# A change to a kernel

A Trainium2 kernel in Tile. Each change is traced through the code before it is run; then its result is given, and at the end why.

## The inputs

From the reference program:

~~~python
D_MODEL = 1024
BATCH = 1
SEQ = 1024
DEPTH = 1
POOL_WINDOWS = (2, 4, 8, 16)
N_POOL_GROUPS = len(POOL_WINDOWS)
POOL_WIDTH = D_MODEL
POOL_GROUP = POOL_WIDTH // N_POOL_GROUPS
HEAD_DIM = 64
N_Q_HEADS = D_MODEL // HEAD_DIM
N_KV_HEADS = 2
GQA_GROUP = N_Q_HEADS // N_KV_HEADS
WINDOW = 128
BLOCK = 128
ROPE_DIM = HEAD_DIM // 4
ROPE_THETA = 500000.0
Q_WIDTH = N_Q_HEADS * HEAD_DIM
KV_WIDTH = N_KV_HEADS * HEAD_DIM
D_FF = 2816
CONV_WIDTH = 3
EPS = 1e-6
IN_WIDTH = POOL_WIDTH + Q_WIDTH + 2 * KV_WIDTH + 2 * D_MODEL
DEPTH_2 = 2
CTX_LEN = 256
GRID_W = 64
Q_BLOCK = 128
ROPE_THETA_2 = 10000.0
NORM_EPS = 1e-6
N_MIXERS = 2
GQA_HEADS = 16
GQA_KV_HEADS = 4
GQA_GROUP_2 = GQA_HEADS // GQA_KV_HEADS
GQA_HEAD_DIM = 64
GQA_WIDTH = GQA_HEADS * GQA_HEAD_DIM
GQA_KV_WIDTH = GQA_KV_HEADS * GQA_HEAD_DIM
GQA_IN_COLS = 2 * GQA_KV_WIDTH + 2 * GQA_WIDTH
GQA_CTX_COLS = 2 * GQA_KV_WIDTH
MLA_HEADS = 16
MLA_NOPE = 64
MLA_ROPE = 32
MLA_V = 64
MLA_Q_LORA = 384
def setup_inputs(seed=0):
    out = dict(first_inputs(seed))
    for name, value in second_inputs(seed + 1).items():
        if name != "x":
            out[name + "_2"] = value
    return out
def setup_inputs(seed=0):
    import zlib
    import numpy as np
    out = dict(_drawn_inputs(seed))
    spreads = {}
    factors = {'b_gate': 2.956,
     'q_norm': 8.0,
     'k_norm': 8.0,
     'sinks': 8.0,
     'conv_b': 4.179,
     'ctx_2': 8.0,
     'c_ctx_2': 4.734,
     'l0_b_mod_2': 8.0,
     'l0_norm_2': 8.0,
     'l0_q_norm_2': 8.0,
     'l0_k_norm_2': 8.0,
     'l1_b_mod_2': 8.0,
     'l1_norm_2': 8.0,
     'l1_kv_a_norm_2': 8.0,
     'l1_q_a_norm_2': 8.0,
     'l1_w_q_b_2': 5.495,
     'l1_q_norm_2': 8.0,
     'l1_k_nope_norm_2': 8.0,
     'l1_k_rope_norm_2': 8.0}
    for name, (base, spread) in spreads.items():
        noise = np.random.default_rng([zlib.crc32(name.encode()), seed]).standard_normal(out[name].shape)
        drawn = base * np.exp(spread * noise) if base else spread * noise
        out[name] = __import__('jax').numpy.asarray(drawn.astype(out[name].dtype))
    for name, factor in factors.items():
        out[name] = (out[name] * factor).astype(out[name].dtype)
    return out
~~~

## The kernel

This version passes the check below. Parts that the changes do not touch are left out, as marked.

~~~python
from contextlib import ExitStack, nullcontext
import concourse.bass as bass
import concourse.tile as tile
from concourse import mybir
from concourse.masks import make_identity
F32 = mybir.dt.float32
F32R = mybir.dt.float32r
BF16 = mybir.dt.bfloat16
I32 = mybir.dt.int32
AF = mybir.ActivationFunctionType
ALU = mybir.AluOpType
AX = mybir.AxisListType
PSUM = bass.MemoryType.PSUM
DRAM = bass.MemoryType.DRAM
P = 128
D = 1024
S = 1024
L = 256
KD = D // P
EPS = 1e-6
NEG = -1.0e30
FF = 2816
# ... lines 23 to 31 stand in the diff
    ("n2", 8), ("cw", 132), ("cb", 44), ("l0n", 8), ("l0b", 24), ("l1n", 8), ("l1b", 24),
]
# ... lines 34 to 39 left out
class Unit:
    def __init__(self):
        self.pts = {}
class Kernel:
    def __init__(self, ctx, tc, I, out, dbg=None):
        self.ctx, self.tc, self.nc, self.I, self.out = ctx, tc, tc.nc, I, out
# ... lines 46 to 49 left out
        self.qsbufs, self.qdbufs = 4, 1
        self.nw = self.wlo = 0
        self.pin = None
    def pri(self, key):
        n = CFG[2]["pri"].get(key)
        return self.tc.high_priority(n) if n else nullcontext()
    def t(self, pool, tag, shape, dt, bufs):
        self.n += 1
        return pool.tile(list(shape), dt, tag=tag, name=f"{tag}_{self.n}", bufs=bufs)
    def w2(self, tag, bufs, n=512, dt=F32):
        return self.t(self.B, tag, (P, n), dt, bufs)
    def sm(self, n, dt=F32):
        return self.t(self.SM, f"sm{n}", (P, n), dt, 24 if n <= 8 else 8)
    def ps(self, tag, dt=F32, shape=(P, 512)):
        return self.t(self.G, tag, shape, dt, self.gbufs[tag])
    def dram(self, name, shape, dt=F32):
        return self.DR.tile(list(shape), dt, tag=name, name=name, bufs=1)
# ... lines 67 to 69 left out
    def store(self, dst, src, key):
        queue = self.nc.gpsimd if key in CFG[2]["sq"] else self.nc.sync
        queue.dma_start(dst, src)
# ... lines 73 to 75 left out
    def split(self, hi, lo, src):
        self.nc.scalar.copy(hi, src)
        self.nc.vector.tensor_tensor(lo, src, hi.bitcast(F32), op=ALU.subtract)
    def high(self, e, hi, src):
        if e == "A":
            self.nc.scalar.copy(hi, src)
        else:
            self.engine(e).tensor_scalar(hi, src, 1.0, 1.0, ALU.mult, ALU.mult)
    def engine(self, e):
        return self.nc.gpsimd if e == "P" else self.nc.vector
    def load_w(self, src, n, tag="w"):
        with self.pri("w"):
            return self.load_w_(src, n, tag)
    def load_w_(self, src, n, tag="w"):
# ... lines 90 to 92 left out
        raw = self.t(pool, tag + "r", (P, size), F32, nr)
        hi = self.t(pool, tag + "h", (P, size), F32R, nh)
        lo = self.t(pool, tag + "l", (P, size), F32R, nh)
# ... lines 96 to 98 left out
        eng = nc.gpsimd if self.wlo and self.nw % self.wlo == 0 else nc.vector
        eng.tensor_tensor(lo[:, :n], raw[:, :n], hi[:, :n].bitcast(F32), op=ALU.subtract)
        return hi, lo
    def load_wk(self, src, K, width, tag="w"):
        per = self.wb[tag][0] // width
        out = []
        for k0 in range(0, K, per):
# ... lines 106 to 116 left out
    def proj_fm(self, w, x, evac, order, K=KD, tag="GF", wtag="w"):
# ... lines 118 to 124 left out
    def rsqrt(self, src, n, mult, post=1.0):
        with self.pri("r"):
            return self.rsqrt_(src, n, mult, post)
    def rsqrt_(self, src, n, mult, post=1.0):
# ... lines 129 to 174 left out
        rb = self.w2("nacc", 1)[:, :n]
        nc.scalar.copy(rb, pb[:, :n])
        return rb
    def norm_apply(self, rb, xs, n, outs, scale, shift=None, step=512, spare=()):
        with self.pri("a"):
            return self.norm_apply_(rb, xs, n, outs, scale, shift, step, spare)
    def norm_apply_(self, rb, xs, n, outs, scale, shift=None, step=512, spare=()):
        nc = self.nc
        tag, bufs = self.nh
# ... lines 184 to 207 left out
        nc, tc, ctx = self.nc, self.tc, self.ctx
# ... lines 209 to 227 left out
    def transpose_blocks(self, src, dst, tag, evac="act"):
# ... lines 229 to 243 left out
        nc, I = self.nc, self.I
# ... lines 245 to 278 left out
    def head_norm(self, ps, nh, d, post, tag="q"):
        nc = self.nc
        sq = self.w2(tag + "d", self.qdbufs)[:, :nh * d]
# ... lines 282 to 301 left out
        for a0, a1 in ((0, 8), (8, 0)):
# ... lines 303 to 309 left out
    def block1(self):
        nc, tc, I = self.nc, self.tc, self.I
# ... lines 312 to 316 left out
        self.KV = op("KV")
# ... lines 318 to 320 left out
        self.T = op("T1", "right")
        self.G = es.enter_context(tc.tile_pool(name="G1", bufs=1, space=PSUM, reuse_waits="tile"))
        self.mask = self.KV.tile([P, 2, 256], F32, name="mask")
        self.load(self.mask, I["c_mask"])
        self.invcount = self.KV.tile([P, 4, 16], F32, name="invcount")
# ... lines 326 to 332 stand in the diff
            self.load(x, I["xT"][k, :, c * 512:c * 512 + 512])
            return x
# ... lines 335 to 338 left out
        def make_h(rb, xs):
            H = [(self.t(self.H, "h", (P, 512), F32R, 16), self.t(self.H, "h", (P, 512), F32R, 16))
                 for _ in range(KD)]
            self.norm_apply(rb, xs, 512, lambda k: H[k], lambda k: self.so["n1"][:, k:k + 1], step=CFG[2]["step"],
                            spare=CFG[2]["spare"])
# ... lines 344 to 346 left out
        H = make_h(self.norm_stats(lambda k: X[k], 512, "GX"), lambda k: X[k])
        self.rope_tables_b1()
        for c in range(2):
# ... lines 350 to 355 left out
            gates = iter(())
# ... lines 357 to 365 left out
            ahead(0)
            ahead(1)
# ... lines 368 to 374 stand in the diff
                    back = self.window_front(ch, 4 * c + t, q1[:, 4 * j:4 * j + 4], K[ch // 2], V[ch // 2])
                    while pend:
                        pend.pop()()
                    self.advance(fills, CFG[2]["fill"][c][i])
                    pend.append(lambda back=back, bt=bt, t=t: back(bt, t))
                ahead(i + 2)
                if u == 1:
                    gates = self.attn_gate(c, ch, xfm, bt)
                if c == 0 and i == CFG[2]["stats"]:
                    rb = self.norm_stats(lambda k: x_load(k, 1), 512, "GX")
# ... lines 385 to 387 left out
            if c == 0:
# ... lines 389 to 393 left out
                H = make_h(rb, xs)
# ... lines 395 to 399 left out
    def advance(self, gens, n):
        while gens and n:
            try:
                next(gens[0])
                n -= 1
            except StopIteration:
                gens.pop(0)
# ... lines 407 to 436 left out
        nc, I = self.nc, self.I
# ... lines 438 to 464 left out
        nc, tc, I = self.nc, self.tc, self.I
# ... lines 466 to 468 left out
        T = op("T2", "right")
# ... lines 470 to 515 left out
        for ci, kk in enumerate(FF_CHUNKS):
# ... lines 517 to 532 left out
    def keys_b1(self, c, xtm, K, V):
        nc = self.nc
        w = self.load_wk(self.I["w_kv"], KD, 256, "v")
        for t0 in (4 * c, 4 * c + 2):
            ps_t = self.ps("GQ")
            self.pair_tm(ps_t, xtm, w, t0, 256)
            pv = ps_t.rearrange("p (t c) -> p t c", t=2)
            kc = self.w2("qb", 2)[:, :256]
            nc.scalar.copy(kc.rearrange("p (t c) -> p t c", t=2), pv[:, :, 0:128])
            kn = self.head_norm(kc, 4, 64, 1.0)
            kg = self.partial_rope_b1(kn, self.so["b1k"], t0, 2)
            src = kg.rearrange("p (h j) -> p h j", h=4).unsqueeze(2).to_broadcast([P, 4, 2, 64])
            hl = self.t(self.T, "qs", (P, 2, 4, 2, 64), F32R, 2)
            self.split(hl[:, 0], hl[:, 1], src)
            for kv in range(2):
                for part in range(2):
                    self.transpose_blocks(
# ... lines 550 to 556 stand in the diff
        qn = self.head_norm(ps_t, 8, 64, 0.125)
        qg = self.partial_rope_b1(qn, self.so["b1q"], t0, 4)
        hl = self.t(self.T, "qs", (P, 8, 2, 64), F32R, 2)
        self.split(hl[:, :, 0, :], hl[:, :, 1, :], qg.rearrange("p (h j) -> p h j", h=8))
        def rest():
            q1 = self.t(self.T, "q1", (P, 8, P), F32R, 2)
            self.transpose_blocks([hl[:, i].rearrange("p a j -> p (a j)") for i in range(8)],
                                  [q1[:, 0:4].rearrange("p a j -> p (a j)"),
                                   q1[:, 4:8].rearrange("p a j -> p (a j)")], "GX")
            return q1
        return rest
    def pool_branch(self, c, g, xfm, carry, before):
        nc, I = self.nc, self.I
        win = WINDOWS[g]
        ph, us, sums, tps = [], [], [], []
# ... lines 572 to 583 left out
        def window_sums(j):
            cur = us[j]
            sh = 1
            while sh < win:
                nx = self.t(self.T, "u", (P, 528), F32, 4)
                lo = 2 * sh - 1
# ... lines 590 to 604 left out
        def gate(j):
            def ev_g(m, _, ps):
                tp = self.w2("tp", 4)
# ... lines 608 to 632 left out
        yield
    def attn_gate(self, c, g, xfm, bt):
        nc = self.nc
        tas = []
        def evac(m, _, ps):
            ta = self.w2("tp", 4)
            nc.scalar.activation(ta, ps, AF.Tanh, bias=self.bg2[:, 8 + m:9 + m], scale=0.5)
            tas.append(ta)
        for j in range(2):
# ... lines 642 to 650 stand in the diff
    def window_front(self, ch, n, q1, K, V):
        with self.pri("wf"):
            return self.window_front_(ch, n, q1, K, V)
    def window_front_(self, ch, n, q1, K, V):
        nc = self.nc
        k0 = max(n - 1, 0)
        mk = self.mask[:, 0 if n else 1]
        p = self.t(self.T, "p", (P, 4, 256), F32, 2)
        for hp in range(2):
# ... lines 660 to 675 left out
        sums = self.sm(4)
        for h in range(4):
            nc.scalar.activation(p[:, h], p[:, h], AF.Exp, bias=nm2[:, h:h + 1], accum_out=sums[:, h:h + 1])
        tot = self.sm(4)
        nc.vector.tensor_tensor(tot, sums, es2, op=ALU.add)
        rs = self.sm(4)
        nc.vector.reciprocal(rs, tot)
        kts = (0, 1) if n else (0,)
        w = P * len(kts)
        for h in range(4):
            nc.gpsimd.tensor_scalar(p[:, h, :w], p[:, h, :w], rs[:, h:h + 1], 1.0, ALU.mult, ALU.mult)
# ... lines 687 to 710 stand in the diff
            return self.scores_rest_(u)
    def scores_rest_(self, u):
        nc = self.nc
        np_ = len(u.qs[0])
# ... lines 715 to 721 stand in the diff
        u.s2 = [None, None]
        u.p = [None, None]
    def scores_main(self, u, j):
        with self.pri("s"):
            return self.scores_main_(u, j)
    def scores_main_(self, u, j):
        nc = self.nc
        np_ = len(u.qs[0])
        s2 = self.ps("S2", shape=(P, 1024))
# ... lines 731 to 737 stand in the diff
        nm = self.sm(1)
# ... lines 739 to 741 left out
    def exp_rest(self, u, j):
        with self.pri("e"):
            return self.exp_rest_(u, j)
    def exp_rest_(self, u, j):
        u.p[j] = self.t(self.T, "p", (P, 1280), F32, self.pbufs)
# ... lines 747 to 754 left out
    def attn_sums(self):
        sums = self.t(self.T, "sums", (P, 2, 16), F32, 2)
# ... lines 757 to 766 left out
    def attn_finish(self, sums, order, o, y):
        nc = self.nc
        tot = self.sm(16)
        nc.vector.tensor_tensor(tot, sums[:, 0], sums[:, 1], op=ALU.add)
        rs = self.sm(16)
        nc.vector.reciprocal(rs, tot)
        hl = self.t(self.T, "rhl", (P, 2, 2, 4, 2), F32R, 1)
        src = rs.rearrange(order, a=2, i=2)
        nc.vector.tensor_scalar(hl[:, :, 0], src, 0.5, None, ALU.mult)
        nc.vector.scalar_tensor_tensor(hl[:, :, 1], src, 0.5, hl[:, :, 0].bitcast(F32), ALU.mult, ALU.subtract)
        yield
        pt = self.ps("GX", F32R)
        for i in range(2):
            nc.tensor.transpose(pt[0:16, i * P:(i + 1) * P], hl[:, i].rearrange("p b m a -> p (b m a)"), self.identr)
        rt = self.t(self.T, "rt", (16, 2, P), F32R, 1)
        nc.scalar.copy(rt, pt[0:16, 0:256].bitcast(F32).rearrange("p (i j) -> p i j", i=2))
        yield
        for i in range(2):
            pb = self.ps("GX")
            for m in range(4):
                nc.tensor.matmul(pb[:, m * P:(m + 1) * P], lhsT=self.sel[:, m].rearrange("c a d -> c (a d)"),
                                 rhs=rt[:, i], start=True, stop=True)
            cs = slice(512 * i, 512 * i + 512)
            nc.vector.tensor_tensor(o[:, cs], pb, o[:, cs], op=ALU.mult)
            yield
            yield from y(i, o[:, cs])
    def probs(self, u, k0, kk, js):
        with self.pri("p"):
# ... lines 795 to 847 stand in the diff
            elif o == "er" and u:
                self.exp_rest(u, 0)
# ... lines 850 to 877 stand in the diff
            q = [u] + q[:3]
            self.attn_step(*q, fill)
        for _ in range(3):
            q = [None] + q[:3]
            self.attn_step(*q, fill)
# ... lines 883 to 905 left out
    def h_tiles(self, pool, tag, n, bufs):
        out = []
        for _ in range(KD):
            hl = self.t(pool, tag, (P, 2, n), F32R, bufs)
            out.append((hl[:, 0], hl[:, 1]))
# ... lines 911 to 914 left out
    def l0_proj(self, H0, hc, make_h1, pools):
        nc, I = self.nc, self.I
# ... lines 917 to 923 stand in the diff
        def keys(x, w, t0, ctx):
            ps = self.ps("GQ")
            self.pair_tm(ps, x, w, t0, 256)
            kn = self.head_norm(ps, 8, 64, 1.0)
            kv = kn.rearrange("p (t h d) -> p t h d", t=2, h=4)
            if ctx:
                kg = self.w2("qa", 2).rearrange("p (t h d) -> p t h d", t=2, h=4)
                nc.gpsimd.tensor_tensor(kg.rearrange("p t h d -> p (t h) d"), kv.rearrange("p t h d -> p (t h) d"),
                                        self.so["l0k"].unsqueeze(1).to_broadcast([P, 8, 64]), op=ALU.mult)
            else:
                kg = self.axial_rope(kv, kc, ks, t0, 4, 64, "qa")
            src = kg.rearrange("p t h d -> p (t h) d")
            hls = []
            hi = self.t(self.T, "qs", (P, 8, 2, 64), F32R, self.qsbufs)
            lo = self.t(self.T, "qs", (P, 8, 2, 64), F32R, self.qsbufs)
            srcb = src.unsqueeze(2).to_broadcast([P, 8, 2, 64])
            self.split(hi, lo, srcb)
            def rest():
                for g in range(4):
                    for part, hl in enumerate((hi, lo)):
                        dst = self.Kc[g][:, part] if ctx else self.K[g][part][:, t0 * P:(t0 + 2) * P]
                        self.transpose_blocks([hl[:, t * 4 + g].rearrange("p a j -> p (a j)") for t in range(2)],
                                              [dst], "GX")
            lag.append(rest)
        def values(x, w, t0, ctx):
            ps = self.ps("GQ")
# ... lines 950 to 956 stand in the diff
                self.pair_tm(ps, x, w, t0, 256)
                qn = self.head_norm(ps, 8, 64, 0.125)
                qv = qn.rearrange("p (t h d) -> p t h d", t=2, h=4)
                if ctx:
# ... lines 961 to 979 left out
        def tm(units):
            w = self.load_wk(src(chunks[0][0]), KD, 256, "v")
            for i, (_, f) in enumerate(chunks):
                for j, (x, t0, ctx) in enumerate(units):
                    if j == len(units) - 1 and i + 1 < len(chunks):
                        nxt = self.load_wk(src(chunks[i + 1][0]), KD, 256, "v")
# ... lines 986 to 991 left out
        def gate(c, H, fill=lambda: None):
# ... lines 993 to 1018 left out
    def l0_ctx(self, Y):
# ... lines 1020 to 1022 left out
        def front(i):
            m, t = units[i]
            g, hp = m // 2, m % 2
# ... lines 1026 to 1028 left out
            ps = self.ps("GQ").rearrange("p (j k) -> p j k", j=2)
# ... lines 1030 to 1044 left out
        def turn(i):
            p = st[i]
            tp = self.ps("GQ")
            for k in range(2):
# ... lines 1049 to 1075 stand in the diff
                nc.gpsimd.tensor_tensor(gs, gs, self.co, op=ALU.mult)
                self.split(*Y[m], gs)
# ... lines 1078 to 1085 left out
    def l0_attn(self):
        nc, I = self.nc, self.I
        def units():
            for qt in range(8):
                gs = self.t(self.T, "gs", (P, S), F32, 1)
# ... lines 1091 to 1094 left out
                o = self.t(self.T, "oo", (P, S), F32, 2)
                sums = self.attn_sums()
                if qt in (0, 4):
                    Y = [self.t(self.YP, "y", (P, 2, 512), F32R, 8) for _ in range(8)]
                for g in range(4):
                    q1 = self.t(self.T, "q1", (P, 4, P), F32R, 3)
                    nc.gpsimd.dma_start(q1, self.q_d[qt, g].rearrange("p (h j) -> p h j", h=4))
                    for hp in range(2):
# ... lines 1103 to 1121 stand in the diff
                                v = v.rearrange("p (m j) -> p m j", m=4)
# ... lines 1123 to 1130 stand in the diff
                                self.advance(fills, 1)
                            fills.append(self.attn_finish(sums, "p (i m a) -> p i m a", o, y))
                            if qt == 3:
                                fills.append(self.l0_out(0, lambda k, _: (Y[k][:, 0], Y[k][:, 1]), y_x, pin=pins[0]))
                            elif qt == 7:
                                self.Y = Y
                        u.back = back
                        yield u
# ... lines 1139 to 1143 left out
    def l0_out(self, c, y, x_tile, tag="GX", wtag="w", pin=None):
        nc, I = self.nc, self.I
# ... lines 1146 to 1163 left out
    def l1_proj(self, H0, hc, make_h1, right, tabs):
        nc, I = self.nc, self.I
        self.KVN = [self.t(right, f"kvn{u}", (P, 4, 256), F32R, 1) for u in range(5)]
        self.KR = self.t(right, "kr", (P, S + L), F32R, 1)
        qn_tiles = {}
        qc, qs, kc, ks = tabs
# ... lines 1170 to 1174 left out
                ps = self.ps("GQ")[:, 0:288]
# ... lines 1176 to 1212 left out
                ps = self.ps("GQ")[:, 0:384]
# ... lines 1214 to 1231 left out
                ps = self.ps("GQ")[:, 0:384]
# ... lines 1233 to 1253 left out
        def gate(c, H):
            def evac(m, _, ps):
                th = self.w2("qc", 1)
                nc.scalar.activation(th, ps, AF.Tanh, scale=0.5)
                gs = self.w2("gs", 2)
# ... lines 1259 to 1263 left out
        def half(c, H, extra):
# ... lines 1265 to 1274 left out
            for ch in range(4):
                self.advance(g, CFG[2]["gates"][c][2 * ch])
                w = self.load_wk(I["l1_w_qb"][ch], 3, 384, "v")
                for t0 in (4 * c, 4 * c + 2):
                    queries(ch, w, t0)
                    if t0 == 4 * c:
                        self.advance(g, CFG[2]["gates"][c][2 * ch + 1])
            self.advance(g, 9)
        half(0, H0, [])
        H1 = make_h1()
        half(1, H1, [(view(hc), 0, True)])
# ... lines 1286 to 1292 stand in the diff
        for u in range(5):
            ps = self.ps("GX")
            kvn = self.KVN[u]
            for i in range(2):
# ... lines 1297 to 1311 stand in the diff
        yield
        def split_k(us):
# ... lines 1314 to 1323 stand in the diff
            for u, hl in hls:
                pt = self.ps("GX", F32R)
                for h in range(2):
                    for t in range(2):
                        nc.tensor.transpose(pt[:, (2 * h + t) * P:(2 * h + t + 1) * P],
                                            hl[:, 2 * t + h].rearrange("p a d -> p (a d)"), self.identr)
                nc.scalar.copy(K2[:, :, u * 256:(u + 1) * 256], pt.bitcast(F32).rearrange("p (h j) -> p h j", h=2))
        hls = []
        for u in range(8):
# ... lines 1333 to 1336 left out
            yield
        self.heads[hp] = (K2, V2, [])
    def l1_queries(self, hp, h):
        nc = self.nc
# ... lines 1341 to 1347 stand in the diff
            qnp = qf[:, ts, 0:64].unsqueeze(2).to_broadcast([P, 4, 2, 64])
            qr = qf[:, ts, 64:96].unsqueeze(2).to_broadcast([P, 4, 2, 32])
            s1 = self.t(self.T, "s1", (P, 4, 2, 64), F32R, 2)
# ... lines 1351 to 1358 stand in the diff
            ts = slice(4 * half, 4 * half + 4)
            for i, s in enumerate(parts[half]):
                v = s.rearrange("p t a d -> p t (a d)") if i < 2 else s.rearrange("p t a b d -> p t (a b d)")
                self.transpose_blocks([v[:, t] for t in range(4)], [qq[i][:, ts]], "GX")
                if half == 1 and i == 2:
                    self.heads[hp][2].append(qq)
                yield
    def l1_attn(self):
        nc = self.nc
        self.heads = {}
# ... lines 1369 to 1414 stand in the diff
    def l1_out(self):
        nc, I = self.nc, self.I
        Y = {}
        for k in range(KD):
            for c in range(2):
                yf = self.w2("yf", 3)
                self.load(yf, self.y1_d[k, :, c * 512:c * 512 + 512])
# ... lines 1422 to 1433 left out
def build(tc, I, out, dbg=None, stage=9):
    with ExitStack() as ctx:
        kk = Kernel(ctx, tc, I, out, dbg)
        pool = lambda name, side=None, **kw: tc.tile_pool(name=name, bufs=1, side=side, reuse_waits="tile", **kw)
        e_w = ExitStack()
        kk.S1 = e_w.enter_context(pool("S1", "right"))
        kk.setup()
        kk.W = e_w.enter_context(pool("W", "right"))
        kk.x2_d = kk.dram("x2_d", [KD, P, S])
        kk.wlo = CFG[2]["wlo"][0]
        kk.block1()
        e_x, e_h, e_g, e_b = ExitStack(), ExitStack(), ExitStack(), ExitStack()
        kk.G = e_g.enter_context(pool("G2", space=PSUM))
        kk.gbufs = {"GF": 2, "GV": 2, "GD": 2, "GN": 2}
        kk.B = e_b.enter_context(pool("B2", "right"))
        kk.XP = e_x.enter_context(pool("X", "right"))
        kk.X1 = [kk.t(kk.XP, f"x1_{k}", (P, S), F32, 1) for k in range(KD)]
        hp = e_h.enter_context(pool("H2"))
        kk.H2 = [(kk.t(hp, f"h{k}", (P, S), F32R, 1), kk.t(hp, f"l{k}", (P, S), F32R, 1)) for k in range(KD)]
        kk.wlo = CFG[2]["wlo"][1]
        kk.out_b1()
        kk.wlo = CFG[2]["wlo"][2]
# ... lines 1456 to 1458 left out
        hp = e_hl.enter_context(pool("H3"))
# ... lines 1460 to 1463 left out
        kk.HP = hp
# ... lines 1465 to 1476 left out
        kk.B = e_b.enter_context(pool("B3"))
        kk.q_d = kk.dram("q_d", [10, 4, P, 512])
        kk.g_d = kk.dram("g_d", [8, P, S + L])
        kk.x3_d = kk.dram("x3_d", [KD, P, S])
        kk.c1_d = kk.dram("c1_d", [KD, P, L])
        e_g, e_kv, e_p = ExitStack(), ExitStack(), ExitStack()
        kk.G = e_g.enter_context(pool("G3", space=PSUM))
        kk.gbufs = {"GQ": 3, "GF": 2, "GX": 2, "GN": 1}
        right = e_kv.enter_context(pool("KV0", "right"))
        kk.SP = e_p.enter_context(pool("S2P"))
        kk.load_small(kk.SP, "small2", SMALL2)
        kk.l0_tabs = {}
        kk.WV = e_p.enter_context(pool("WV2"))
        kk.wb["v"] = CFG[2]["wv2"]
        kk.nsq = 1
        kk.T = e_p.enter_context(pool("T3"))
# ... lines 1493 to 1504 left out
        kk.wlo = CFG[2]["wlo"][3]
# ... lines 1506 to 1511 left out
        kk.W = e_w.enter_context(pool("W2"))
        kk.wb["w"] = CFG[2]["w2"]
        kk.YP = e_y.enter_context(pool("Y4"))
        kk.G = e_g.enter_context(pool("G4", space=PSUM))
        kk.gbufs = {"S2": 2, "SR": 1, "GX": 3}
        kk.T = e_p.enter_context(pool("T4"))
        kk.attn_cfg(CFG[0])
        kk.wlo = CFG[2]["wlo"][4]
# ... lines 1520 to 1523 left out
        kk.qt_d = kk.dram("qt_d", [4, 8, P, 384])
        kk.g1_d = kk.dram("g1_d", [8, P, S])
        kk.y1_d = kk.dram("y1_d", [8, P, S])
        e_g, e_kv, e_p = ExitStack(), ExitStack(), ExitStack()
        kk.G = e_g.enter_context(pool("G5", space=PSUM))
        kk.gbufs = {"GQ": 3, "GF": 2, "GX": 2, "GN": 1}
        kk.nsq = 2
        right = e_kv.enter_context(pool("KV1", "right"))
        kk.B = e_p.enter_context(pool("B5", "right"))
        hp = e_p.enter_context(pool("H5", "right"))
# ... lines 1534 to 1539 left out
        def make_h(c):
            H = kk.h_tiles(hp, "h", 512, 8)
# ... lines 1542 to 1552 left out
        kk.WV = e_p.enter_context(pool("WV3"))
        kk.SP = e_p.enter_context(pool("S3P"))
# ... lines 1555 to 1558 left out
        kk.T = e_p.enter_context(pool("T5"))
# ... lines 1560 to 1563 left out
        kk.wlo = CFG[2]["wlo"][5]
# ... lines 1565 to 1569 left out
        kk.W = e_w.enter_context(pool("W3"))
        kk.wb["w"] = (512, 1, 1)
        kk.G = e_g.enter_context(pool("G6", space=PSUM))
        kk.gbufs = {"S2": 2, "SR": 1, "GX": 3}
        kk.T = e_p.enter_context(pool("T6"))
        kk.attn_cfg(CFG[1])
        kk.wlo = CFG[2]["wlo"][6]
# ... lines 1577 to 1582 left out
        kk.W = e_w.enter_context(pool("W4"))
# ... lines 1584 to 1683 left out
~~~

## The check

Each version is built for the chip and then run in the instruction-level simulator with its race detector on. The run must end, and the outputs must be finite and agree with the reference within bounds. A version can fail by a data race, a semaphore race, a deadlock, NaN or inf, wrong values, a read of memory that it has not written, or a refusal by the build. The simulator fills memory that was never written with NaN and refuses most reads of bytes that still belong to an earlier tile. Tile gives a tile its slot at its first write; tiles of one tag take their slots in the order in which the code first writes them, while other ready work may be reordered; a deadlock over slots is found when the kernel is built.

## Change 1, to the kernel above

~~~diff
--- before.py
+++ after.py
@@ -23,9 +23,9 @@
 NFF = FF // P
 FF_CHUNKS = (4, 4, 4, 4, 3, 3)
 WINDOWS = (2, 4, 8, 16)
-CFG = [dict(order="er w4 a0 sr f a1 f w8 e0 e1 b0 f b1 m0 m1 c v0 f", how="DRRRP", raw=4, p=5, pt=7, eng="DDP", nx=0),
-       dict(order="f er e0 w4 e1 a0 a1 f b0 sr f m0 b1 f c w8 v0 m1", how="PDRRR", raw=4, p=3, pt=8, eng="DPPADPPD", nx=0),
-       dict(step=512, spare=(1, 4, 7), stats=5, ctx=2, out=3, wlo=(3, 2, 4, 3, 3, 3, 0, 4), pri={}, pin=3, hold=(), fill=((2,) * 8, (2,) * 8), gates=((1, 1, 1, 1, 0, 1, 3, 1), (1,) * 8), eng0="APDADDDD", wv3=(1024, 2, 4), wv2=(512, 4, 6), w0=(512, 3, 4), wv1=(512, 2, 4), w4=(512, 3, 4), w2=(512, 2, 4), sq=("qt", "y1", "q"))]
+CFG = [dict(order="er w0 a0 sr f a1 f e0 e1 b0 f b1 m0 m1 c f", how="ADAAD", p=5, pt=11, eng="PP"),
+       dict(order="f er e0 w0 e1 a0 a1 f b0 sr f m0 b1 f c f m1", how="ADAAD", p=3, pt=11, eng="PPPP"),
+       dict(step=512, spare=(1, 4, 7), stats=5, ctx=2, out=3, wlo=(3, 2, 4, 3, 3, 3, 0, 4), pri={}, pin=3, hold=(), fill=((2,) * 8, (2,) * 8), gates=((1, 1, 1, 1, 0, 1, 3, 1), (1,) * 8), eng0="DAPD", wv3=(1024, 2, 4), wv2=(512, 4, 6), w0=(512, 3, 4), wv1=(512, 2, 4), w4=(512, 3, 4), w2=(512, 2, 4), sq=("qt", "y1", "q"))]
 RSQRT_MAGIC = float(0x5F1FFFF9)
 SMALL1 = [
     ("n1", 8), ("b1q", 64), ("b1k", 64), ("sink", 16), ("bgate", 16), ("pscale", 8),
@@ -326,7 +326,7 @@
         self.load(self.invcount, I["c_inv"])
         self.y_d = self.dram("y_d", [KD, P, S])
         K = [[self.t(self.KV, f"K{kv}{p}", (P, S), F32R, 1) for p in range(2)] for kv in range(2)]
-        V = [self.t(self.KV, f"V{kv}", (P, 8, P), F32R, 1) for kv in range(2)]
+        V = [self.t(self.KV, f"V{kv}", (P, 8, 64), F32, 1) for kv in range(2)]
         carry = [self.t(self.KV, f"uc{m}", (P, 16), F32, 1) for m in range(8)]
         def x_load(k, c, tag="x"):
             x = self.w2(tag, 2)
@@ -368,7 +368,7 @@
             for i, (ch, u) in enumerate(units):
                 q1 = stage.pop(i)()
                 if u == 0:
-                    bt = [self.t(self.T, "bt", (P, 512), F32, 3) for _ in range(2)]
+                    bt = self.t(self.T, "bt", (P, 2, 512), F32, 2)
                     fills.append(self.pool_branch(c, ch, xfm, carry, gates))
                 for j in range(2):
                     t = 2 * u + j
@@ -550,7 +550,7 @@
                         [hl[:, part, t * 2 + kv].rearrange("p a j -> p (a j)") for t in range(2)],
                         [K[kv][part][:, t0 * P:(t0 + 2) * P]], "GX")
                 vs = pv[:, :, 128 + kv * 64:192 + kv * 64]
-                self.split(V[kv][:, t0:t0 + 2, 0:64], V[kv][:, t0:t0 + 2, 64:128], vs)
+                nc.scalar.copy(V[kv][:, t0:t0 + 2], vs)
     def queries_b1(self, xtm, w, t0):
         ps_t = self.ps("GQ")
         self.pair_tm(ps_t, xtm, w, t0, 256)
@@ -642,9 +642,9 @@
             self.proj_fm(lambda m: self.I["w_g"][8 + m], xfm, evac, [(2 * g + j, (0,))])
             yield
         for j in range(2):
-            nc.vector.scalar_tensor_tensor(bt[j], tas[j], 1.0, bt[j], ALU.add, ALU.mult)
+            nc.vector.scalar_tensor_tensor(bt[:, j], tas[j], 1.0, bt[:, j], ALU.add, ALU.mult)
             y = self.yy[2 * g + j]
-            nc.vector.scalar_tensor_tensor(y, bt[j], 0.5, y, ALU.mult, ALU.add)
+            nc.vector.scalar_tensor_tensor(y, bt[:, j], 0.5, y, ALU.mult, ALU.add)
             queue = nc.gpsimd if g == 3 else nc.sync
             queue.dma_start(self.y_d[2 * g + j, :, c * 512:c * 512 + 512], y)
         yield
@@ -687,24 +687,16 @@
         def back(bt, blk):
             po = self.ps("GO")
             order = (0, 2, 1, 3)
-            nmm = 2 * len(kts)
-            i = 0
             for kt in kts:
                 tp = self.ps("GX")
                 for j, h in enumerate(order):
                     nc.tensor.transpose(tp[:, j * P:(j + 1) * P], p[:, h, kt * P:(kt + 1) * P], self.ident)
-                hl = self.t(self.T, "pt", (P, 2, 512), F32R, 2)
-                self.split(hl[:, 0], hl[:, 1], tp)
-                for part in range(2):
-                    nc.tensor.matmul(po, lhsT=V[:, k0 + kt], rhs=hl[:, part], start=i == 0, stop=i == nmm - 1)
-                    i += 1
-            t = self.w2("ot", 1)
-            nc.scalar.copy(t[0:64, :], po[64:128, :])
-            for m in range(2):
-                for half in range(2):
-                    col = slice(half * 256 + m * P, half * 256 + (m + 1) * P)
-                    nc.vector.tensor_tensor(bt[m][half * 64:half * 64 + 64, blk * P:(blk + 1) * P],
-                                            po[0:64, col], t[0:64, col], op=ALU.add)
+                pt = self.t(self.T, "pt", (P, 512), F32, 3)
+                nc.scalar.copy(pt, tp)
+                for a in range(2):
+                    nc.tensor.matmul(po[64 * a:64 * a + 64, 0:256], lhsT=V[:, k0 + kt],
+                                     rhs=pt[:, 256 * a:256 * a + 256], start=kt == 0, stop=kt == kts[-1])
+            nc.vector.tensor_copy(bt[:, :, blk * P:(blk + 1) * P], po[:, 0:256].rearrange("p (m j) -> p m j", m=2))
         return back
     def scores_rest(self, u):
         with self.pri("s"):
@@ -715,7 +707,7 @@
         u.sr = self.ps("SR", shape=(P, 2, 256))
         for j in range(2):
             for i in range(np_):
-                nc.tensor.matmul(u.sr[:, j], lhsT=u.qs[j][i], rhs=u.k_rest[i], start=i == 0, stop=i == np_ - 1)
+                nc.tensor.matmul(u.sr[:, j], lhsT=u.qs[j][i], rhs=u.k_rest[j][i], start=i == 0, stop=i == np_ - 1)
         nmb = self.sm(2)
         nc.vector.tensor_reduce(nmb, u.sr, axis=AX.X, op=ALU.max, negate=True)
         u.nm = [nmb[:, j:j + 1] for j in range(2)]
@@ -731,7 +723,7 @@
         for c in range(u.n_main // 512):
             for i in range(np_):
                 nc.tensor.matmul(s2[:, c * 512:(c + 1) * 512], lhsT=u.qs[j][i],
-                                 rhs=u.k_main[i][:, c * 512:(c + 1) * 512],
+                                 rhs=u.k_main[j][i][:, c * 512:(c + 1) * 512],
                                  start=i == 0, stop=i == np_ - 1)
         nma = self.sm(1)
         nc.vector.tensor_reduce(nma, s2[:, :u.n_main], axis=AX.X, op=ALU.max, negate=True)
@@ -795,53 +787,32 @@
             return self.probs_(u, k0, kk, js)
     def probs_(self, u, k0, kk, js):
         nc = self.nc
-        if js[0] == 0:
-            if kk == 4:
-                u.pts[k0] = [self.t(self.T, "pt", (P, 4, 2, P), F32R, self.ptbufs) for _ in range(2)]
-            else:
-                both = self.t(self.T, "pt", (P, 2, 2, 2, P), F32R, self.ptbufs)
-                u.pts[k0] = [both[:, 0], both[:, 1]]
         tp = self.ps("GX")
-        for a, j in enumerate(js):
-            for i in range(kk):
+        for i in range(kk):
+            for a, j in enumerate(js):
                 o = (i * len(js) + a) * P
                 nc.tensor.transpose(tp[:, o:o + P], u.p[j][:, (k0 + i) * P:(k0 + i + 1) * P], self.ident)
-        n = kk * len(js) * P
-        how = self.how[(k0 // 4) * 2 + js[0]]
-        hi, lo = (a[:, :kk, js[0]:js[-1] + 1] for a in u.pts[k0])
-        shape = lambda x: x.rearrange("p (k j q) -> p k j q", k=kk, j=len(js))
-        if how == "S":
-            src = shape(tp[:, :n])
-            nc.scalar.copy(hi, src)
+        pt = self.t(self.T, "pt", (P, 512), F32, self.ptbufs)
+        if self.how[(k0 // 4) * 2 + js[0]] == "A":
+            nc.scalar.copy(pt, tp)
         else:
-            raw = self.t(self.T, "raw", (P, 512), F32, self.rawbufs)[:, :n]
-            nc.scalar.copy(raw, tp[:, :n])
-            src = shape(raw)
-            eng = nc.vector if how in "DQN" else nc.gpsimd
-            eng.tensor_scalar(hi, src, 1.0, 1.0, ALU.mult, ALU.mult)
-        if how in "MN":
-            cut = kk // 2
-            for eng, ks in ((nc.vector, slice(0, cut)), (nc.gpsimd, slice(cut, kk))):
-                eng.tensor_tensor(lo[:, ks], src[:, ks], hi[:, ks].bitcast(F32), op=ALU.subtract)
-            return
-        eng = nc.gpsimd if how in "PQ" else nc.vector
-        eng.tensor_tensor(lo, src, hi.bitcast(F32), op=ALU.subtract)
-    def values(self, u, k0, kk):
+            nc.vector.tensor_copy(pt, tp)
+        for i in range(kk):
+            for a, j in enumerate(js):
+                o = (i * len(js) + a) * P
+                u.pts[(k0 + i, j)] = pt[:, o:o + P]
+    def values(self, u):
         with self.pri("v"):
-            return self.values_(u, k0, kk)
-    def values_(self, u, k0, kk):
+            return self.values_(u)
+    def values_(self, u):
         nkt = (u.n_main + 256) // P
-        if k0 == 0 or not u.n_main:
-            u.po = self.ps("GX")
-        for i in range(kk):
-            kt = k0 + i
-            for part in range(2):
-                self.nc.tensor.matmul(u.po[:, 0:256], lhsT=u.v(kt), rhs=u.pts[k0][part][:, i].rearrange("p j q -> p (j q)"),
-                                      start=kt == 0 and part == 0, stop=kt == nkt - 1 and part == 1)
+        po = self.ps("GX")[:, 0:P]
+        for kt in range(nkt):
+            for j in range(2):
+                self.nc.tensor.matmul(po[64 * j:64 * j + 64], lhsT=u.v(kt, j), rhs=u.pts.pop((kt, j)),
+                                      start=kt == 0, stop=kt == nkt - 1)
+        u.back(po)
     def attn_step(self, nu, u, bu, vu, fill):
-        un = u is not None and u.n_main
-        bn = bu is not None and bu.n_main
-        nn = nu is not None and nu.n_main
         for o in self.order.split():
             if o == "f":
                 fill()
@@ -850,28 +821,20 @@
                 self.exp_rest(u, 1)
             elif o == "sr" and nu:
                 self.scores_rest(nu)
-            elif o[0] == "m" and nn:
+            elif o[0] == "m" and nu:
                 self.scores_main(nu, int(o[1]))
-            elif o[0] == "e" and un:
+            elif o[0] == "e" and u:
                 self.exp_main(u, int(o[1]))
-            elif o[0] == "a" and bn:
+            elif o[0] == "a" and bu:
                 self.probs(bu, 0, 4, (int(o[1]),))
-            elif o[0] == "b" and bn:
+            elif o[0] == "b" and bu:
                 self.probs(bu, 4, 4, (int(o[1]),))
             elif o == "c" and bu:
-                self.probs(bu, 8 if bn else 0, 2, (0, 1))
-            elif o[0] in "vw":
-                x = bu if o[0] == "v" else vu
-                k0 = int(o[1])
-                if x and x.n_main:
-                    self.values(x, k0, 2 if k0 == 8 else 4)
-                elif x and k0 == 8:
-                    self.values(x, 0, 2)
-                if x and k0 == 8:
-                    x.back(x.po)
+                self.probs(bu, 8, 2, (0, 1))
+            elif o[0] == "w" and vu:
+                self.values(vu)
     def attn_cfg(self, c):
-        self.order, self.how, self.rawbufs, self.pbufs, self.ptbufs = (c[k] for k in ("order", "how", "raw", "p", "pt"))
-        self.eng, self.nx = c["eng"], c["nx"]
+        self.order, self.how, self.pbufs, self.ptbufs, self.eng = (c[k] for k in ("order", "how", "p", "pt", "eng"))
     def attn_run(self, units, fill=lambda: None):
         q = [None] * 4
         for u in units:
@@ -917,7 +880,7 @@
         right, left = pools
         self.K = [[self.t(right, f"k{g}{p}", (P, S), F32R, 1) for p in range(2)] for g in range(4)]
         self.Kc = [self.t(right, f"kc{g}", (P, 2, L), F32R, 1) for g in range(4)]
-        self.V = self.t(right, "v", (P, 10, 4, P), F32R, 1)
+        self.V = self.t(right, "v", (P, 10, 4, 64), F32, 1)
         qc, qs = self.l0_tabs["q"]
         kc, ks = self.l0_tabs["k"]
         lag = []
@@ -950,7 +913,7 @@
             self.pair_tm(ps, x, w, t0, 256)
             kt = 8 if ctx else t0
             pv = ps.rearrange("p (t h d) -> p t h d", t=2, h=4)
-            self.split(self.V[:, kt:kt + 2, :, 0:64], self.V[:, kt:kt + 2, :, 64:128], pv)
+            nc.scalar.copy(self.V[:, kt:kt + 2], pv)
         def queries(g):
             def f(x, w, t0, ctx):
                 ps = self.ps("GQ")
@@ -1049,27 +1012,21 @@
                 for j in range(2):
                     o = (2 * k + j) * P
                     nc.tensor.transpose(tp[:, o:o + P], p[:, j, k * P:(k + 1) * P], self.ident)
-            raw = self.w2("qb", 2)
-            nc.scalar.copy(raw, tp)
-            pt = self.t(self.T, "qs", (P, 8, 2, 64), F32R, self.qsbufs).rearrange("p a b d -> p (a b d)")
-            nc.gpsimd.tensor_scalar(pt[:, 0:512], raw, 1.0, 1.0, ALU.mult, ALU.mult)
-            nc.vector.tensor_tensor(pt[:, 512:1024], raw, pt[:, 0:512].bitcast(F32), op=ALU.subtract)
+            pt = self.w2("qb", 2)
+            nc.scalar.copy(pt, tp)
             st[i] = pt
         def back(i):
             m, t = units[i]
             pt = st.pop(i)
-            po = self.ps("GQ")[:, 0:256]
+            po = self.ps("GQ")[:, 0:P]
             for k in range(2):
-                for part in range(2):
-                    nc.tensor.matmul(po, lhsT=self.V[:, 8 + k, m // 2], rhs=pt[:, 512 * part + 256 * k:][:, 0:256],
-                                     start=k == 0 and part == 0, stop=k == 1 and part == 1)
-            x = self.w2("qd", 1)[:, 0:256]
-            nc.scalar.copy(x[0:64], po[64:128])
+                for j in range(2):
+                    o = (2 * k + j) * P
+                    nc.tensor.matmul(po[64 * j:64 * j + 64], lhsT=self.V[:, 8 + k, m // 2], rhs=pt[:, o:o + P],
+                                     start=k == 0, stop=k == 1)
             if t == 0:
                 self.co = self.t(self.T, "co", (P, 256), F32, 2)
-            for j in range(2):
-                nc.vector.tensor_tensor(self.co[64 * j:64 * j + 64, t * P:(t + 1) * P], po[0:64, j * P:(j + 1) * P],
-                                        x[0:64, j * P:(j + 1) * P], op=ALU.add)
+            nc.vector.tensor_copy(self.co[:, t * P:(t + 1) * P], po)
             if t == 1:
                 gs = self.t(self.T, "cg", (P, 256), F32, 2)
                 self.load(gs, self.g_d[m, :, S:S + L])
@@ -1103,19 +1060,12 @@
                         m = 2 * g + hp
                         u = Unit()
                         u.qs = [[q1[:, 2 * hp + j]] * 2 for j in range(2)]
-                        u.k_main, u.k_rest = self.K[g], [self.Kc[g][:, i] for i in range(2)]
+                        u.k_main, u.k_rest = [self.K[g]] * 2, [[self.Kc[g][:, i] for i in range(2)]] * 2
                         u.n_main = S
-                        u.v = lambda kt, g=g: self.V[:, kt, g]
+                        u.v = lambda kt, j, g=g: self.V[:, kt, g]
                         u.sums, u.col = sums, 2 * m
                         def back(po, m=m, gs=gs, o=o, sums=sums, qt=qt, Y=Y):
-                            t = self.t(self.T, "ot", (P, 256), F32, 2)
-                            nc.scalar.copy(t[0:64], po[64:128, 0:256])
-                            for j in range(2):
-                                nc.vector.tensor_tensor(o[64 * j:64 * j + 64, m * P:(m + 1) * P],
-                                                        po[0:64, j * P:(j + 1) * P],
-                                                        t[0:64, j * P:(j + 1) * P], op=ALU.add)
-                            om = o[:, m * P:(m + 1) * P]
-                            self.engine(self.eng[0]).tensor_tensor(om, om, gs[:, m * P:(m + 1) * P], op=ALU.mult)
+                            nc.vector.tensor_tensor(o[:, m * P:(m + 1) * P], po, gs[:, m * P:(m + 1) * P], op=ALU.mult)
                             if m < 7:
                                 return
                             def y(i, v):
@@ -1123,8 +1073,8 @@
                                 sl = slice((qt % 4) * P, (qt % 4 + 1) * P)
                                 for k in range(4):
                                     yh, yl = (Y[4 * i + k][:, a, sl] for a in range(2))
-                                    self.high(self.eng[1], yh, v[:, k])
-                                    self.engine(self.eng[2]).tensor_tensor(yl, v[:, k], yh.bitcast(F32), op=ALU.subtract)
+                                    self.high(self.eng[0], yh, v[:, k])
+                                    self.engine(self.eng[1]).tensor_tensor(yl, v[:, k], yh.bitcast(F32), op=ALU.subtract)
                                     if k % 2:
                                         yield
                             while fills:
@@ -1286,7 +1236,7 @@
     def l1_heads(self, hp):
         nc, I = self.nc, self.I
         K2 = self.t(self.T, "k2", (P, 2, S + L), F32R, 2)
-        V2 = self.t(self.T, "v2", (P, 10, 2, P), F32R, 2)
+        V2 = self.t(self.T, "v2", (P, 10, 2, 64), F32, 2)
         w = self.load_wk(I["l1_w_kvb"][hp], 2, 256)
         kg = self.t(self.T, "kg", (P, 5, 4, 64), F32, 1)
         ss = self.sm(20)
@@ -1297,15 +1247,11 @@
                 self.mm3(ps[:, i * 256:(i + 1) * 256],
                          [(tuple(kvn[:, 2 * a + k, i * P:(i + 1) * P] for a in range(2)), w[k]) for k in range(2)])
             pv = ps.rearrange("p (a d) -> p a d", a=4)
-            vp = self.t(self.T, "raw", (P, 512), F32, self.rawbufs)[:, 0:256].rearrange("p (a d) -> p a d", a=4)
             nc.scalar.copy(kg[:, u], pv[:, :, 0:64])
-            nc.scalar.copy(vp, pv[:, :, 64:128])
+            nc.scalar.copy(V2[:, 2 * u:2 * u + 2].rearrange("p t h d -> p (t h) d"), pv[:, :, 64:128])
             sq = self.t(self.T, "ka", (P, 4, 64), F32, 1)
             nc.scalar.activation(sq, kg[:, u], AF.Square)
             nc.vector.tensor_reduce(ss[:, 4 * u:4 * u + 4], sq, axis=AX.X, op=ALU.add)
-            vv = V2[:, 2 * u:2 * u + 2].rearrange("p t h d -> p (t h) d")
-            self.high(self.eng[0], vv[:, :, 0:64], vp)
-            self.engine(self.eng[1]).tensor_tensor(vv[:, :, 64:128], vp, vv[:, :, 0:64].bitcast(F32), op=ALU.subtract)
             yield
         r = self.rsqrt(ss, 20, 1.0 / 64)
         yield
@@ -1314,10 +1260,10 @@
             hls = []
             for u in us:
                 rb = r[:, 4 * u:4 * u + 4].unsqueeze(2).to_broadcast([P, 4, 64])
-                self.engine(self.eng[2]).tensor_tensor(kg[:, u], kg[:, u], rb, op=ALU.mult)
+                self.engine(self.eng[0]).tensor_tensor(kg[:, u], kg[:, u], rb, op=ALU.mult)
                 hl = self.t(self.T, "kc", (P, 4, 2, 64), F32R, 4)
-                self.high(self.eng[3], hl[:, :, 0], kg[:, u])
-                self.engine(self.eng[4]).tensor_tensor(hl[:, :, 1], kg[:, u], hl[:, :, 0].bitcast(F32), op=ALU.subtract)
+                self.high(self.eng[1], hl[:, :, 0], kg[:, u])
+                self.engine(self.eng[2]).tensor_tensor(hl[:, :, 1], kg[:, u], hl[:, :, 0].bitcast(F32), op=ALU.subtract)
                 hls.append((u, hl))
             return hls
         def stack_k(hls):
@@ -1341,7 +1287,7 @@
         qf = self.t(self.T, "qh", (P, 8, 96), F32, 1)
         o = (hp % 2) * 192 + h * 96
         self.load(qf, self.qt_d[hp // 2, :, :, o:o + 96].rearrange("t p j -> p t j"))
-        qq = [self.t(self.T, "q", (P, 8, P), F32R, 6) for _ in range(3)]
+        qq = [self.t(self.T, "q", (P, 8, P), F32R, 12) for _ in range(3)]
         parts = []
         for half in range(2):
             ts = slice(4 * half, 4 * half + 4)
@@ -1351,8 +1297,8 @@
             s2 = self.t(self.T, "s2", (P, 4, 2, 64), F32R, 2)
             s3 = self.t(self.T, "s3", (P, 4, 2, 2, 32), F32R, 2)
             for hi, lo, x in ((s1, s2, qnp), (s3[:, :, :, 0], s3[:, :, :, 1], qr)):
-                self.high(self.eng[5], hi, x)
-                self.engine(self.eng[6]).tensor_tensor(lo, x, hi.bitcast(F32), op=ALU.subtract)
+                self.high(self.eng[1], hi, x)
+                self.engine(self.eng[3]).tensor_tensor(lo, x, hi.bitcast(F32), op=ALU.subtract)
             parts.append((s1, s2, s3))
             yield
         for half in range(2):
@@ -1369,46 +1315,35 @@
         nxt = []
         self.attn_select()
         eng, self.eng = self.eng, CFG[2]["eng0"]
-        self.advance([self.l1_heads(0), self.l1_queries(0, 0)], 99)
+        self.advance([self.l1_heads(0), self.l1_queries(0, 0), self.l1_queries(0, 1)], 99)
         self.eng = eng
         def units():
             for hp in range(8):
                 K2, V2, Q = self.heads[hp]
-                nxt.append(self.l1_queries(hp, 1))
                 gs = self.t(self.T, "gs", (P, S), F32, 1)
                 self.load(gs, self.g1_d[hp])
                 o = self.t(self.T, "oo", (P, S), F32, 2)
                 sums = self.attn_sums()
-                for h in range(2):
-                    if h == 1:
-                        while len(Q) < 2:
-                            self.advance(nxt, 1)
-                    for qp in range(4):
-                        u = Unit()
-                        u.qs = [[q[:, 2 * qp + j] for q in Q[h]] for j in range(2)]
-                        u.k_main = [K2[:, h, 0:S], K2[:, h, 0:S], self.KR[:, 0:S]]
-                        u.k_rest = [K2[:, h, S:S + L], K2[:, h, S:S + L], self.KR[:, S:S + L]]
-                        u.n_main = S
-                        u.v = lambda kt, V2=V2, h=h: V2[:, kt, h]
-                        u.sums, u.col = sums, 8 * h + 2 * qp
-                        def back(po, h=h, qp=qp, o=o, gs=gs, hp=hp, sums=sums):
-                            t = self.t(self.T, "ot", (P, 256), F32, 1)
-                            nc.scalar.copy(t[0:64], po[64:128, 0:256])
-                            nc.vector.tensor_tensor(o[64 * h:64 * h + 64, qp * 256:qp * 256 + 256],
-                                                    po[0:64, 0:256], t[0:64], op=ALU.add)
-                            if h == 1:
-                                oq = o[:, qp * 256:qp * 256 + 256]
-                                self.engine(self.eng[7]).tensor_tensor(oq, oq, gs[:, qp * 256:qp * 256 + 256], op=ALU.mult)
-                            if h == 0 or qp < 3:
-                                return
-                            def y(i, v):
-                                self.store(self.y1_d[hp, :, 512 * i:512 * i + 512], v, "y1")
-                                yield
-                            nxt.insert(0, self.attn_finish(sums, "p (a i m) -> p i m a", o, y))
-                        u.back = back
-                        yield u
-                        if 4 * h + qp == self.nx and hp < 7:
-                            nxt.extend([self.l1_heads(hp + 1), self.l1_queries(hp + 1, 0)])
+                for qt in range(8):
+                    u = Unit()
+                    u.qs = [[q[:, qt] for q in Q[h]] for h in range(2)]
+                    u.k_main = [[K2[:, h, 0:S], K2[:, h, 0:S], self.KR[:, 0:S]] for h in range(2)]
+                    u.k_rest = [[K2[:, h, S:S + L], K2[:, h, S:S + L], self.KR[:, S:S + L]] for h in range(2)]
+                    u.n_main = S
+                    u.v = lambda kt, h, V2=V2: V2[:, kt, h]
+                    u.sums, u.col = sums, 2 * qt
+                    def back(po, qt=qt, o=o, gs=gs, hp=hp, sums=sums):
+                        nc.vector.tensor_tensor(o[:, qt * P:(qt + 1) * P], po, gs[:, qt * P:(qt + 1) * P], op=ALU.mult)
+                        if qt < 7:
+                            return
+                        def y(i, v):
+                            self.store(self.y1_d[hp, :, 512 * i:512 * i + 512], v, "y1")
+                            yield
+                        nxt.insert(0, self.attn_finish(sums, "p (i m a) -> p i m a", o, y))
+                    u.back = back
+                    yield u
+                    if qt == 0 and hp < 7:
+                        nxt.extend([self.l1_heads(hp + 1), self.l1_queries(hp + 1, 0), self.l1_queries(hp + 1, 1)])
                 self.advance(nxt, 99)
         self.attn_run(units(), lambda: self.advance(nxt, 1))
         self.advance(nxt, 99)
~~~

### Trace

1. Hunks, in order.
- CFG: new `order`, `how`, `eng` and `eng0` strings; `p` is 5 and 3, `pt` is 11, `raw` and `nx` go.
- Block 1: V becomes (P,8,64) F32. `bt` becomes one (P,2,512) tile with 2 buffers. The value product is plain F32 into two partition halves of a GO bank.
- scores: `k_rest[j][i]` and `k_main[j][i]`.
- probs/values: `pt` becomes (P,512) F32, keyed `(k0+i, j)`, and all ten key tiles are consumed in one `values`.
- attn_step: `w0` replaces w4/w8/v0.
- l0: V and the context path become F32, and back is one multiply from PSUM.
- l1_heads: the `raw` staging of V is gone, and V2 is written straight from GX PSUM.
- l1_queries: tag `q` goes from 6 to 12 buffers.
- l1_attn: one unit per qt carries both heads, and heads and both queries of hp+1 are queued after qt 0.

2. Does the block 1 layout agree? `tp` holds heads 0,2,1,3. For a=0, `rhs=pt[:, 0:256]` is heads 0,2 into partitions 0-63; for a=1 it is heads 1,3 into 64-127. `po[:, 0:256]` as (m j) gives head 2m+a at half a, where the removed code put it. V is written by `nc.scalar.copy(V[kv][:, t0:t0+2], vs)` with shape [P,2,64]. lhsT has 64 columns and the output 64 partitions, and both operands are F32.

3. Do the two open groups of one bank clear each other? The groups for a=0 and a=1 each use `start=kt == 0`. The Trainium skill's PSUM page puts the clear at the bank times the written 32-partition quadrants. Half 0 is quadrants 0-1 and half 1 is quadrants 2-3, so they are disjoint. The same holds for `po[64*j:64*j + 64]` in `values_` and l0_ctx. Both halves are column tiles, not row tiles.

4. `bt` slots: formerly three single tiles served two per head group, so the next group's second tile already needed the earlier group's first. Now two whole pairs fit, so this is looser. `bt` grows from 6 to 8 KiB and `pt` shrinks from 8 to 6 KiB.

5. Probabilities: a0, a1, b0 and b1 fill 512 columns each with o = i*128. `c` has kk=2 and js=(0,1), so o = (2i+a)*128, again 512 columns. The whole copy `nc.scalar.copy(pt, tp)` therefore reads only written columns. Keys 0-9 times j 0-1 are all set before `pts.pop`. `how` is indexed 0..4 and has length 5. Five pt tiles per unit with 11 buffers leave no pressure, as `w0` consumes one unit's five in the next step.

6. Operands: `back` multiplies po (PSUM) by gs (SBUF) on VectorE, one PSUM input, legal. eng "PP" covers indices 0..1, and "PPPP" and "DAPD" cover indices 0..3. The GpSimd uses read o, kg, qf, r and the `hi` parts; kg, qf, o and the `hi` parts are SBUF tiles, and r was read by `eng[2]`="P" before. In the l1 ordering, `u.col = 2*qt` with `"p (i m a)"` gives qt=4i+m and head a, which matches o's columns.

7. Space in T6: q +24 KiB; pt 32 to 22 KiB; raw -8; v2 20 to 10 KiB; ot -1. The net is -5 KiB. In T4, pt plus raw falls from 36 to 22 KiB. Nothing overflows.

8. Who frees V2's slot, and when? `V2 = self.t(..., "v2", (P, 10, 2, 64), F32, 2)` has two slots. V2(2) needs the slot of V2(0), whose last reader is `values` of unit 7 (hp 0, qt 7). With `q = [u] + q[:3]`, unit n is nu in step n, u in n+1, bu in n+2 and vu in n+3. So unit 7 runs probs in step 9 and values in step 10.

9. When is l1_heads(2) traced? After step 7, `self.advance(nxt, 99)` empties nxt. Unit 8 (hp 1, qt 0) is yielded and step 8 runs with nxt empty. On resumption `if qt == 0 and hp < 7` queues l1_heads(2). Each `f` then advances one yield, and l1_heads has its first yield at the end of the u=0 trip. The order has five `f` tokens, so step 9 traces u=0..4.

10. GX first writes in step 9, from "f er e0 w0 e1 a0 a1 f b0 sr f m0 b1 f c f m1": heads u0; po of unit 6; a0 and a1 of unit 7; heads u1; b0; heads u2; b1; heads u3; c; heads u4. GX has three slots (`"GX": 3`).

11. Does a heads GX tile leave without V2(2)? It is read by `nc.scalar.copy(kg[:, u], ...)` and by `nc.scalar.copy(V2[:, 2 * u:2 * u + 2]..., pv[:, :, 64:128])`. The second is V2(2)'s first write and needs V2(0) released, which needs values of unit 7. So u0 keeps a slot. Po(6), a0 and a1 pass through the other two. u1 keeps a second slot, and b0 passes through the third. u2 then takes the third. All three are held by tiles whose V copies wait.

12. Can unit 7 still finish? Its b1 transposes write a GX tile ordered after u2, and no slot is free. `values_` of unit 7 needs `u.pts` for keys 4-7 of j=1, produced by b1, and then c, and then its own GX tile in step 10. The cycle: V2(2) waits on values(7); values(7) waits on b1's GX tile; b1 waits on a slot held by heads u0, u1 or u2; those wait on V2(2). Reordering of ready work does not help, because first writes within a tag keep code order.

13. Does the same count condemn the passing code, which had two v2 slots too? There `nxt.append(self.l1_queries(hp, 1))` stood first in the queue with 2+6=8 yields, and four `f` per step spent them in steps 8 and 9. Heads(2) began in step 10, when all probs of unit 7 had been traced and its po had its slot from `v0` in step 9. V also left PSUM through `raw` (four buffers), so GX was never held. The remaining w4/w8 of unit 7 needed neither tag. The model agrees with a pass there; both protections are removed here.

14. K2 and q: K2(0) and q(0) are last read by unit 7's scores in step 7, before heads(2), so two K2 and twelve q slots suffice. The `p` tag with 3 buffers makes `er` of u wait on bu's transposes, as before; on its own that wait clears.

15. Weighing: layouts, PSUM quadrants, engines and space all close. The slot cycle between GX and v2 at l1_heads(2) depends on counts visible in the code and not on timing. It is found while the build allocates slots, before any value is computed. The forecast is a deadlock; the remaining doubt lies in how Tile treats a release that depends on readers later in the code.

Verdict before the run: it deadlocks (chance of passing: 36 in 100).

### Result

The version deadlocked.

~~~text
DeadlockException: Deadlock detected!
Tile gs_6936_29646 (needed by I-29647, InstDMACopy from kernel.py::69) is waiting for a slot of tag 'gs' of pool 'T6' (bufs=1); all of that tag's slots are held by gs_6722_28753.
Tile wr_7454_31869 (needed by I-31872, InstDMACopy from kernel.py::69) is waiting for a slot of tag 'wr' of pool 'W3' (bufs=1); all of that tag's slots are held by wr_7208_30808.
Tile wh_7209_30809 (needed by I-30812, InstTensorCopy from kernel.py::97) is waiting for a slot of tag 'wh' of pool 'W3' (bufs=1); all of that tag's slots are held by wh_6963_29748.
Tile qh_7340_31418 (needed by I-31419, InstDMACopy from kernel.py::69) is waiting for a slot of tag 'qh' of pool 'T6' (bufs=1); all of that tag's slots are held by qh_7142_30547.
Tile s1_7146_30552 (needed by I-30555, InstTensorScalarPtr from kernel.py::83) is waiting for a slot of tag 's1' of pool 'T6' (bufs=2); all of that tag's slots are held by s1_7098_30362, s1_7105_30385.
Tile s3_7148_30554 (needed by I-30557, InstTensorScalarPtr from kernel.py::83) is waiting for a slot of tag 's3' of pool 'T6' (bufs=2); all of that tag's slots are held by s3_7100_30364, s3_7107_30387.
Tile v2_6961_29746 (needed by I-29769, InstTensorCopy from kernel.py::1251) is waiting for a slot of tag 'v2' of pool 'T6' (bufs=2); all of that tag's slots are held by v2_6655_28476, v2_6734_28790.
Tile sums_7430_31771 (needed by I-31772, InstMemset from kernel.py::749) is waiting for a slot of tag 'sums' of pool 'T6' (bufs=2); all of that tag's slots are held by sums_6938_29649, sums_7184_30710.
Tile p_6970_29775 (needed by I-29776, InstActivation from kernel.py::739) is waiting for a slot of tag 'p' of pool 'T6' (bufs=3); all of that tag's slots are held by p_6939_29651, p_6940_29653, p_6969_29773.
Tile SR_6980_29840 (needed by I-29841, InstMatmult from kernel.py::710) is waiting for a slot of tag 'SR' of pool 'G6' (bufs=1); all of that tag's slots are held by SR_6948_29700.
[cut]
~~~

## Trying a fix

Steps 8 to 12 found this. In the message, v2_6961 waits with both T6 slots held by v2_6655 and v2_6734; gs_6936 waits on gs_6722 likewise. The GX lines are cut. Queuing the next heads after qt 2 places values(7) ahead of them.

~~~diff
--- before.py
+++ after.py
@@ -1343,5 +1343,5 @@
                     u.back = back
                     yield u
-                    if qt == 0 and hp < 7:
+                    if qt == 2 and hp < 7:
                         nxt.extend([self.l1_heads(hp + 1), self.l1_queries(hp + 1, 0), self.l1_queries(hp + 1, 1)])
                 self.advance(nxt, 99)
~~~

After qt 2 of hp 1, step 10 has traced po(7) and its back, so every writer and reader that V2(0) awaits precedes the first GX tile of l1_heads(2). No buffer is added. Five `f` tokens in each of five remaining steps leave work over, which `self.advance(nxt, 99)` finishes before the next heads are read. Left-out yields and a fault hidden behind this cycle, or later in the run, are the remaining risk. Chance of passing: 80 in 100.

The patched version passed the check.

The run confirms that the patched version builds and passes the check; it was not run on a chip. The patch cures the fault for the check. It gives up overlap: the next heads and queries are queued two units later, and what the `f` tokens leave is traced in `self.advance(nxt, 99)`. A third `v2` buffer is another place to mend, at 5 KiB by the shape of `V2`, and no run shown tests it.

## Why change 1 failed

The deciding rule is the check's: tiles of one tag are first written in code order, each into a freed slot. Before the change two things protected these lines. With two `v2` slots, `l1_queries(hp, 1)` stood first in the queue and delayed heads(2) to step 10. V also left PSUM through `raw`, so for V's copy a GX tile did not wait directly for a `v2` slot, only for a `raw` slot.

On a chip. The build stops while the instructions are being ordered, so no program exists and nothing reaches a chip.

The trace in hindsight. Steps 8 to 12 decided it, and their counts hold. The message confirms the `v2` wait, and the pass with heads(2) queued after step 10 agrees with them.

Step 13 is false in "so GX was never held": `raw` has four buffers shared with the probabilities, so a GX tile could wait for a `raw` slot. What matters is that `values(7)` needs none by then. Its four `f`, 8 yields and step 10 recount correctly.

Step 14's `p` wait appears in the report as a consequence of the stalled `b1` and `c`, as the step allowed. The doubt in step 15, about releases by readers later in the code, is settled.

To carry over. When prefetch work is moved earlier or a staging copy out of PSUM is removed, list the first writes of the shared PSUM tag in code order, and check that the tiles waiting for an old buffer cannot fill every slot before the work that frees that buffer gets one.
